# A change to a kernel

A Trainium2 kernel in raw Bass. Each change is traced through the code before it is run; then its result is given, and at the end why.

## The inputs

From the reference program:

~~~python
D_MODEL = 2048
BATCH = 1
SEQ = 256
DEPTH = 1
GDN_HEADS = 8
GDN_HEAD_DIM = 128
GDN_WIDTH = GDN_HEADS * GDN_HEAD_DIM
GDN_CONV = 4
GDN_CHUNK = 64
MOBA_HEADS = 8
MOBA_HEAD_DIM = 128
MOBA_WIDTH = MOBA_HEADS * MOBA_HEAD_DIM
MOBA_BLOCK = 256
MOBA_TOPK = 3
MOBA_Q_CHUNK = 16
REL_BUCKETS = 32
REL_MAX_DIST = 2048
D_FF = ((8 * D_MODEL // 3 + 255) // 256) * 256
PROJ_SPLITS = (GDN_WIDTH,) * 4 + (GDN_HEADS,) * 2 + (MOBA_WIDTH,) * 3 + (D_MODEL,) * 2
D_PROJ = sum(PROJ_SPLITS)
RMS_EPS = 1e-6
NEG_INF = -1e30
DEPTH_2 = 2
N_A = DEPTH_2 // 2
N_B = DEPTH_2 - N_A
A_QK_DIM = 128
A_V_DIM = 2 * A_QK_DIM
A_HEADS = D_MODEL // A_V_DIM
A_WIDTH = A_HEADS * A_V_DIM
B_HEAD_DIM = 128
B_HEADS = D_MODEL // B_HEAD_DIM
B_WIDTH = B_HEADS * B_HEAD_DIM
BLOCK = 128
NEG = -1e30
EPS = 1e-5
DN_ALPHA = (2.0 * DEPTH_2) ** 0.25
DN_BETA = (8.0 * DEPTH_2) ** -0.25
_drawn_inputs = setup_inputs
def setup_inputs(seed=0):
    out = dict(first_inputs(seed))
    for name, value in second_inputs(seed + 1).items():
        if name != "x":
            out[name + "_2"] = value
    return out
def setup_inputs(seed=0):
    import zlib
    import numpy as np
    out = dict(_drawn_inputs(seed))
    spreads = {}
    factors = {'q_norm_w': 4.722,
     'k_norm_w': 4.987,
     'b_mod_2': 5.634,
     'a_lam_q2_2': 2.698,
     'a_lam_k2_2': 8.0,
     'a_subln_g_2': 8.0,
     'kv_b_mod_2': 8.0}
    for name, (base, spread) in spreads.items():
        noise = np.random.default_rng([zlib.crc32(name.encode()), seed]).standard_normal(out[name].shape)
        drawn = base * np.exp(spread * noise) if base else spread * noise
        out[name] = __import__('jax').numpy.asarray(drawn.astype(out[name].dtype))
    for name, factor in factors.items():
        out[name] = (out[name] * factor).astype(out[name].dtype)
    return out
~~~

## The kernel

This version passes the check below. Parts that the changes do not touch are left out, as marked.

~~~python
import math
from contextlib import ExitStack
import numpy as np
import concourse.bass as bass
from concourse import mybir
F32 = mybir.dt.float32
F32R = mybir.dt.float32r
ALU = mybir.AluOpType
ACT = mybir.ActivationFunctionType
AX = mybir.AxisListType
ds = bass.ds
P = 128
T = 256
HALVES = T // P
D = 2048
KD = D // P
H1 = 8
DH = 128
W1 = H1 * DH
# ... lines 20 to 24 left out
COLS = 512
# ... lines 26 to 43 left out
MODS = (6144, 6144, 4096)
MOD_COLS = sum(MODS)
# ... lines 46 to 69 left out
class Chain:
    def __init__(self, engine, sem):
        self.engine, self.sem, self.n = engine, sem, 0
    def inc(self, ins):
        ins.then_inc(self.sem, 1)
        self.n = self.n + 1
    def wait(self):
        self.engine.wait_ge(self.sem, self.n)
# ... lines 78 to 80 left out
def block_kernel(nc, x, norm_mix_w, w_in, conv_w, a_log, dt_bias, gdn_o_norm_w, q_norm_w, k_norm_w,
                 rel_bias, w_branch_gdn, w_branch_moba, w_out, norm_ffn_w, w_ffn_gate, w_ffn_up,
                 w_ffn_down, c_2, w_mod_2, b_mod_2, ln_g_2, ln_b_2, a_w_in_2, a_w_out_2, a_lam_q1_2,
                 a_lam_k1_2, a_lam_q2_2, a_lam_k2_2, a_subln_g_2, kv_w_mod_2, kv_b_mod_2, kv_w_2,
                 kv_b_f_2, b_w_in_2, b_w_out_2, keep_const, early_const, out):
    ctx = ExitStack()
    with ctx:
# ... lines 88 to 103 left out
        gemv_w = place("gemv_w", [P, 2, COLS], F32)
        gemv_acc = place("gemv_acc", [P, COLS], F32)
        gemv_hi = place("gemv_hi", [P, COLS], F32R)
        gemv_row = place("gemv_row", [P, COLS], F32, at[0])
        gemv_lo = place("gemv_lo", [P, COLS], F32R)
# ... lines 109 to 147 left out
        z_sb = half_slot("z_sb", 3, [P, HALVES, W1])
# ... lines 149 to 204 left out
        c_act = small[:, CACT:CACT + KD]
        def sm(col, n=1, p0=0, p1=P):
            return small[p0:p1, col:col + n]
        def over_free(ap, n):
            return ap.unsqueeze(2).broadcast_to([ap.shape[0], ap.shape[1], n])
        def over_heads(ap, n):
            return ap.unsqueeze(1).broadcast_to([ap.shape[0], n, ap.shape[1]])
# ... lines 212 to 216 left out
        spill = nc.dram_tensor("spill", (T, 8 * W1), F32).ap()
# ... lines 218 to 220 left out
        mods = nc.dram_tensor("mods", (MOD_COLS // P, P), F32).ap()
        SPILL_Z, SPILL_QKV, SPILL_GATES = 0, W1, 4 * W1
# ... lines 223 to 232 left out
            ]
            pairs += [(rows[36:36 + KD, 2], by_row(ln_g_2[0])), (rows[36 + KD:36 + 2 * KD, 2], by_row(ln_b_2[0]))]
            for n, v in enumerate((a_lam_q1_2, a_lam_k1_2, a_lam_q2_2, a_lam_k2_2)):
                pairs.append((rows[32 + n:33 + n, 2], v))
            pairs += [
                (sm(ALOG, 1, 32, 32 + H1), a_log[0].unsqueeze(1)), (sm(DTB, 1, 32, 32 + H1), dt_bias[0].unsqueeze(1)),
                (sm(BFC, 1, 0, H3), kv_b_f_2.unsqueeze(1)),
                (sm(RELB, H1, 0, BUCKETS), rel_bias),
            ]
            return pairs
        def halves(ap2d):
            return ap2d.rearrange("(h p) c -> p h c", p=P)
        def sem(name):
            return ctx.enter_context(nc.semaphore(name))
        w_landed = [sem(f"w_landed{s}") for s in range(RING)]
        hi_done, lo_done, w_used = sem("hi_done"), sem("lo_done"), sem("w_used")
        drained = (sem("drainedA"), sem("drainedB"))
# ... lines 250 to 256 stand in the diff
        def signal(name):
            if name not in S:
                S[name] = sem(name)
            return S[name]
        PLAN = [
            ("qkv", 3, 16, 4), ("spill", 8, 16, 0), ("branch", D // COLS, 8, 2), ("w_out", 2, 16, 0),
            ("ffn", FF // COLS, 16, 2), ("down", 2, KF, 0),
            ("v2", 2, 16, 0), ("k2", 2, 16, 4), ("q2", 2, 16, 4), ("g2", 2, 16, 0), ("o2", 2, 16, 0),
# ... lines 265 to 270 stand in the diff
        CUT_AHEAD = {"qkv": 8, "branch": H1 // 2, "ffn": 8, "v2": 8, "o2": 8, "v3": 8, "k3": 8, "o3": 8}
        CUT_IN_BODY = {"branch": 2, "ffn": 2}
        products, unit0, body0, turn0, mod0, cut0 = {}, 0, 0, 0, 0, 0
        for name, bodies, units, turns in PLAN:
            pr = products[name] = Product()
            pr.bodies, pr.units, pr.unit0, pr.body0, pr.ahead0 = bodies, units, unit0, body0, turn0
            pr.turn0, pr.turns = turn0 + TURN_AHEAD.get(name, 0), turns
            pr.mod0, pr.mods = mod0, MOD_IN.get(name, 0)
            pr.cut_ahead0, pr.cut0 = cut0, cut0 + CUT_AHEAD.get(name, 0)
            cut0 = pr.cut0 + bodies * CUT_IN_BODY.get(name, 0)
            unit0, body0, turn0 = unit0 + bodies * units, body0 + bodies, pr.turn0 + bodies * turns
            mod0 += bodies * pr.mods
        UNITS = unit0
        MOD_CHUNKS = MOD_COLS // COLS
        assert mod0 == MOD_CHUNKS
        def mod_part(pr, j, lag):
            part = pr.units // max(pr.mods, 1)
            return j // part if pr.mods and j % part == lag else None
# ... lines 289 to 292 left out
        LV = len(LEVEL_SIZES)
        S2_SLOTS = (3, 9, 15, 21)
        def rest(slots):
            for _ in range(slots):
                yield
        SCORES, PROBS_T, OUTS = (6, 7), 4, 5
        block = ctx.enter_context(nc.Block())
        @block.sync
        def _(sp):
            loads = signal("vectors_in")
            for th in range(HALVES):
                sp.dma_start(xs[:, th], x[0][th * P:(th + 1) * P, :]).then_inc(x_in[th], 16)
                if th == 0:
                    sp.dma_start(keep[:], keep_const[:, 0:KEEP_W]).then_inc(signal("keep_in"), 16)
            for dst, src in vector_rows():
                sp.dma_start(dst, src).then_inc(loads, 16)
            sp.dma_start(early[:], early_const).then_inc(signal("early_in"), 16)
            sp.dma_start(ws_raw[:], w_in[0][:, 4 * W1:4 * W1 + 2 * H1].rearrange("(t p) n -> p t n", p=P)).then_inc(
                signal("ws_in"), 16)
            def load(pr, i, j, w, pair, col):
                if not (isinstance(i, int) and pr.unit0 + i * pr.units + j < RING):
                    sp.wait_ge(lo_done, i * pr.units + (pr.unit0 + j - RING + 1))
                src = w[2 * P * pair:2 * P * (pair + 1), ds(col, COLS)].rearrange("(t p) n -> p t n", p=P)
                sp.dma_start(raw[:, j % RING], src).then_inc(w_landed[j % RING], 16)
            def load_gemv(pr, i, j, w, col):
                if not pr.mods:
                    return
                part = pr.units // pr.mods
                m, k = j // part, j % part
                if k >= KD:
                    return
                n = pr.mod0 + m
# ... lines 325 to 399 stand in the diff
                if bank_read:
                    pe.wait_ge(*bank_read)
                elif not isinstance(n, int) or n >= 2:
                    pe.wait_ge(turn_free, n - 1)
                b = bank[TURN + src.parity]
                for f in range(2):
                    for th in range(HALVES):
                        ins = pe.transpose(b[:, f * T + th * P:f * T + (th + 1) * P], src(f, th), ident)
                ins.then_inc(turned, 1)
            def turn_all(n0, pairs, block_of, bank_read=None):
                for q in range(pairs):
                    def src(f, th, q=q):
                        return block_of(2 * q + f, th)
                    src.parity = (n0 + q) % 2
                    turn(n0 + q, src, bank_read and bank_read(q))
            def turn_stage(pr, i, x):
                pe.wait_ge(drained[x], i * 2 + 2 * (pr.body0 + 1))
                first = pr.turn0 + (2 * x if pr.turns == 4 else 0)
                for q in range(2):
                    def src(f, th, q=q):
                        return stage[:, x, th, (2 * q + f) * P:(2 * q + f + 1) * P]
                    src.parity = (first + q) % 2
                    turn(i * pr.turns + (first + q), src)
            def chunk(pr, i, x, hi, lo, units, between=None):
                if not (isinstance(i, int) and pr.body0 + i == 0):
# ... lines 425 to 440 left out
            def mod_reduce(n):
                pe.wait_ge(gemv_cut, n * 2 + 2)
                pe.matmul(bank[MODB][0:1, :], ones_r[:, 0:1], gemv_hi[:], start=True, stop=False)
                pe.matmul(bank[MODB][0:1, :], ones_r[:, 0:1], gemv_lo[:], start=False, stop=True).then_inc(mod_sum, 1)
            def mod_due(pr, i, j):
                m = mod_part(pr, j, 5)
                if m is not None and not (isinstance(i, int) and i * pr.mods + pr.mod0 + m == 0):
                    mod_reduce(i * pr.mods + (pr.mod0 + m - 1))
                if pr is products["q2"] and i == 0 and j == 5:
                    mod_reduce(MOD_CHUNKS - 1)
            def plain_body(name, i, hi, lo, between=None):
# ... lines 452 to 456 left out
                chunk(pr, i, 0, hi, lo, pr.units // 2, due)
                chunk(pr, i, 1, hi, lo, pr.units // 2, due)
            def plain(name, hi, lo):
                with pe.Fori(0, products[name].bodies) as i:
                    plain_body(name, i, hi, lo)
            def turned_body(name, i, hi, lo, before=None, between=None):
                pr = products[name]
                def due(j):
                    if j == 3 and before:
                        turn_stage(before, before.bodies - 1, 1)
                    elif j == 3 and not (isinstance(i, int) and i == 0):
# ... lines 468 to 494 left out
            with pe.Fori(1, pr.bodies) as i:
# ... lines 496 to 524 left out
            def delta_group(hg):
# ... lines 526 to 536 left out
                def kq(b, first, th):
                    tok = slice(th * P, (th + 1) * P)
                    for h in range(HG):
                        ins = pe.matmul(bank[b][:, h * P:(h + 1) * P], conv_out[:, H1 + HG * hg + h, tok],
                                        conv_out[:, first + HG * hg + h, tok], start=True, stop=True)
# ... lines 542 to 563 left out
                for lv in range(1, LV):
                    last, n, done = lv == LV - 1, 10 * hg + 2 * (lv - 1), 18 * hg + 4 * (lv - 1)
# ... lines 566 to 577 left out
                    if last:
# ... lines 579 to 636 left out
            for _ in mixer:
# ... lines 638 to 682 left out
            def branch_body(i):
                def due(j):
                    if j == 1 and not (isinstance(i, int) and i == 0):
                        turn_mixed(i - 1)
                chunk(pr, i, 0, ya_hi, ya_lo, pr.units // 2, due)
                chunk(pr, i, 1, yb_hi, yb_lo, pr.units // 2)
            branch_body(0)
            with pe.Fori(1, pr.bodies) as i:
# ... lines 691 to 711 left out
            turning_x("w_out", mix_hi, mix_lo, "ffn")
            pr = products["ffn"]
            def ffn_body(i):
                def due(j):
                    mod_due(pr, i, j)
                    if j == 3 and not (isinstance(i, int) and i == 0):
                        turn_stage(pr, i - 1, 1)
                chunk(pr, i, 0, u2_hi, u2_lo, pr.units // 2, due)
                chunk(pr, i, 1, u2_hi, u2_lo, pr.units // 2, due)
            ffn_body(0)
            with pe.Fori(1, pr.bodies) as i:
# ... lines 723 to 794 left out
            pe.wait_ge(mod_copied, MOD_CHUNKS)
# ... lines 796 to 831 left out
        @block.scalar
        def _(act):
# ... lines 834 to 840 left out
            def body(name, i, drain, between=None, limit=UNITS, finish=None):
                pr = products[name]
                half = pr.units // 2
                for j in range(pr.units):
# ... lines 845 to 847 left out
                    if finish and j == pr.units - 2:
                        finish()
                    if not isinstance(i, int) or pr.unit0 + i * pr.units + RING + j < limit:
                        split(pr, i, j)
                    if j % half == half - 1 and not (finish and j == pr.units - 1):
# ... lines 853 to 858 left out
            def mod_copy(n):
# ... lines 860 to 862 left out
                dst = mods[ds(n * 4, 4), :].rearrange("r c -> (r c)").unsqueeze(0)
                act.dma_start(dst, gemv_row[0:1, :]).then_inc(mod_stored, 16)
            def mod_due(pr, i, j):
                m = mod_part(pr, j, 7)
                if m is not None and not (isinstance(i, int) and i * pr.mods + pr.mod0 + m == 0):
                    mod_copy(i * pr.mods + (pr.mod0 + m - 1))
                if pr is products["q2"] and i == 0 and j == 7:
                    mod_copy(MOD_CHUNKS - 1)
# ... lines 871 to 895 left out
            act.activation(c_act, cols[:, C_VEC:C_VEC + KD], ACT.Silu).then_inc(signal("c_ready"), 1)
# ... lines 897 to 910 left out
            def qkv_body(i):
                def between(j):
                    if not isinstance(i, int):
# ... lines 914 to 919 left out
            with act.Fori(1, products["qkv"].bodies) as i:
                qkv_body(i)
            def spill_drain(pr, i, x):
# ... lines 923 to 925 left out
                first = (2 * i + x) * COLS
                func = ACT.Silu if first < SPILL_QKV else ACT.Copy if first < SPILL_GATES else ACT.Sigmoid
# ... lines 928 to 930 left out
                act.dma_start(halves(spill[:, first:first + COLS]), stage[:, x]).then_inc(out_sem, 16)
# ... lines 932 to 1003 left out
            def delta_group(hg):
# ... lines 1005 to 1036 left out
                else:
# ... lines 1038 to 1040 left out
                    act.dma_start(z_sb[:], halves(spill[:, SPILL_Z:SPILL_Z + W1])).then_inc(signal("z_in"), 16)
# ... lines 1042 to 1056 left out
            for _ in mixer:
# ... lines 1058 to 1093 left out
            act.dma_start(gates[:], halves(spill[:, SPILL_GATES:8 * W1])).then_inc(signal("gates_in"), 16)
# ... lines 1095 to 1098 left out
            with act.Fori(1, pr.bodies) as i:
# ... lines 1100 to 1107 left out
            for i in range(2):
                def between(j, i=i):
                    for c in chunks_due(products["w_out"], i, j):
                        u2_high(c)
                body("w_out", i, nothing, between)
# ... lines 1113 to 1131 left out
            with act.Fori(1, pr.bodies - 1) as i:
                body("ffn", i, silu_gate, lambda j: hidden_high(j, i - 1))
            last = pr.bodies - 1
            body("ffn", last, silu_gate, lambda j: hidden_high(j, last - 1), finish=lambda: hidden_high(4, last))
            def mod_rows_in(n):
                r0, r1 = ((0, 48), (48, 128))[n]
                act.wait_ge(mod_stored, 16 * ((r1 * P) // COLS))
                act.dma_start(mod_rows[0:r1 - r0, :], mods[r0:r1, :]).then_inc(signal("mod_rows_in"), 16)
# ... lines 1140 to 1174 left out
            def turned_product(name, dst, scale, before=None):
                pr = products[name]
                for i in range(pr.bodies):
                    def between(j, i=i):
                        if i:
                            second_half(j, pr, i - 1, dst, scale)
                        elif before:
# ... lines 1182 to 1193 left out
            def ln_weights(layer):
                act.dma_start(lng_bc[layer][:], bc_vector(ln_g_2[layer:layer + 1])).then_inc(signal("ln_in"), 16)
                act.dma_start(lnb_bc[layer][:], bc_vector(ln_b_2[layer:layer + 1])).then_inc(signal("ln_in"), 16)
            def layer_tail(name, p, layer, extra=None):
                pr = products[name]
                act.dma_start(gate_bc[:], bc_vector(mods.rearrange("r c -> (r c)")[
                    layer * MODS[0] + 2 * D:layer * MODS[0] + 3 * D].unsqueeze(0))).then_inc(signal("gate_in"), 16)
                act.dma_start(gate_bias[:], bc_vector(b_mod_2[layer:layer + 1, 2 * D:3 * D])).then_inc(signal("gate_in"), 16)
                for n in range(8):
                    hi_of_turn(pr.ahead0 + n, n % 2, operand_of[p][0][:, 2 * n:2 * n + 2])
                if layer:
                    ln_weights(layer)
                def row_sums(c):
                    act.wait_ge(signal("x_mixed"), 8 * layer + 2 * c + 2)
                    for th in range(HALVES):
                        part = slice(c * COLS, (c + 1) * COLS)
                        act.activation(ln_tmp[layer][:, th, part], xs[:, th, part], ACT.Copy,
# ... lines 1211 to 1219 left out
                own.link(act.activation(ln_tmp[layer][:, 0, D - 1:D], sm(E5, 1), ACT.Sqrt, bias=sm(E5, 1)))
                row_sums(3)
                act.wait_ge(signal("row_sums"), 8 * (layer + 1))
                act.wait_ge(signal("mean"), layer + 1)
                for th in range(HALVES):
                    own.link(act.activation(ln_tmp[layer][:, th], xs[:, th], ACT.Square, bias=sm(RCP + 2 + th),
# ... lines 1226 to 1263 left out
            with act.Fori(0, products["v2"].bodies) as i:
# ... lines 1265 to 1288 left out
                body("v3", i, value_drain, between)
            act.wait_ge(signal("forget_arg"), 1)
            own.link(act.activation(zf_sb[0:H3, 0], zf_sb[0:H3, 0], ACT.Exp))
            act.activation(zf_sb[0:H3, 0], zf_sb[0:H3, 0], ACT.Ln, bias=1.0).then_inc(signal("forget_log"), 1)
            act.wait_ge(signal("f_ready"), 1)
            act.dma_start(f_scr, zf_sb[0:H3, 0]).then_inc(signal("f_stored"), 16)
            turned_product("k3", k_t, 1.0)
            act.wait_ge(signal("f_stored"), 16)
            act.wait_ge(signal("x_weighted"), HALVES)
            act.dma_start(f_rows[:], bc_rows(f_scr, H3)).then_inc(signal("f_in"), 16)
            turned_product("q3", q_f, SCALE, (products["k3"], 1, k_t, 1.0))
            gate_product("g3", "f", products["q3"], DH, 1)
            layer_tail("o3", "f", 1)
        @block.vector
        def _(dve):
            own = Chain(dve, dve_own)
            def split(pr, i, j):
# ... lines 1306 to 1321 stand in the diff
            def to_stage(pr, i, x):
                dve.tensor_copy(stage[:, x, 1], acc[x][1][:]).then_inc(drained[x], 1)
            def lo_of_turn(n, parity, dst, hi, scale_col=None):
                dve.wait_ge(turn_hi, n + 1)
                b = bank[TURN + parity]
                if scale_col is None:
                    dve.tensor_tensor(dst, b[:].rearrange("p (f t) -> p f t", f=2), hi.bitcast(F32), ALU.subtract).then_inc(
                        turn_free, 1)
                    return
                for f in range(2):
                    ins = dve.scalar_tensor_tensor(out=dst[:, f], in0=b[:, f * T:(f + 1) * T],
                                                   scalar=cols[:, scale_col + f:scale_col + f + 1],
                                                   in1=hi[:, f].bitcast(F32), op0=ALU.mult, op1=ALU.subtract)
                ins.then_inc(turn_free, 1)
            def los_of_stage(pr, i, x, dst, hi):
                for q in range(2):
                    at_ = ds(i * 4 + 2 * q, 2)
# ... lines 1339 to 1357 left out
            dve.tensor_tensor(ws_lo[:, :, 0:H1], ws_raw[:, :, 0:H1], ws_hi[:, :, 0:H1].bitcast(F32), ALU.subtract)
            dve.tensor_tensor(ws_lo[:, :, 32:32 + H1], ws_raw[:, :, H1:2 * H1], ws_hi[:, :, 32:32 + H1].bitcast(F32),
                              ALU.subtract).then_inc(signal("ws_split"), 1)
            for n in range(8):
                lo_of_turn(n, n % 2, u_lo[:, 2 * n:2 * n + 2], u_hi[:, 2 * n:2 * n + 2], MIX_W + 2 * n)
            for j in range(RING):
                dve.wait_ge(hi_done, j + 1)
                dve.tensor_tensor(w_lo[:, j], raw[:, j], w_hi[:, j].bitcast(F32), ALU.subtract).then_inc(lo_done, 1)
            TAPS = 4
            LINKS = 4 * (TAPS - 1)
            def conv_pair(pr, i, q):
# ... lines 1369 to 1371 left out
                for tap in range(TAPS - 1, -1, -1):
                    s = TAPS - 1 - tap
                    for f in range(2):
# ... lines 1375 to 1378 left out
                            ins = dve.tensor_scalar(dst, src, w, None, ALU.mult)
                        else:
                            ins = dve.scalar_tensor_tensor(out=dst[:, s:T], in0=src[:, 0:T - s], scalar=w, in1=dst[:, s:T],
                                                           op0=ALU.mult, op1=ALU.add)
                    if s < TAPS - 1:
                        own.link(ins)
                ins.then_inc(turn_free, 1)
            def conv_before(j, i):
                for q, at_ in ((2, 4), (3, 5)):
                    if j == at_:
                        conv_pair(products["qkv"], i, q)
            def qkv_body(i):
                def between(j):
                    if not isinstance(i, int):
                        conv_before(j, i - 1)
                    for q, at_ in ((0, 12), (1, 13)):
                        if j == at_:
# ... lines 1396 to 1401 stand in the diff
                qkv_body(i)
            own.n = links + products["qkv"].bodies * LINKS - LINKS // 2
            hd = slice(32, 32 + H1)
            four = "p (h c) -> p h c"
            def delta_net():
                logits = bank[SPARE][hd, 0:T]
                dve.wait_ge(signal("logits"), 1)
                dve.tensor_scalar(gates8[hd, 0], logits, sm(DTB, 1, 32, 40), 0.0, ALU.add, ALU.min).then_inc(
                    signal("logits_read"), 1)
                dve.tensor_scalar(gates8[hd, 1], logits, sm(DTB, 1, 32, 40), 0.0, ALU.add, ALU.max).then_inc(
                    signal("logits_read"), 1)
                dve.wait_ge(signal("logits_read"), 2)
                dve.tensor_tensor(gates8[hd, 0], gates8[hd, 0], gates8[hd, 1], ALU.subtract).then_inc(signal("softplus_arg"), 1)
                yield from rest(2)
                dve.wait_ge(signal("softplus_log"), 1)
                own.link(dve.tensor_tensor(gates8[hd, 1], gates8[hd, 1], gates8[hd, 0], ALU.add))
                own.link(dve.tensor_scalar(gates8[hd, 1], gates8[hd, 1], sm(NEGA, 1, 32, 40), -1.0, ALU.mult, ALU.mult))
                dve.wait_ge(signal("early_in"), 16)
                own.link(dve.tensor_tensor_scan(gates8[hd, 2], early[hd, RESET:RESET + T], gates8[hd, 1], 0.0, ALU.mult, ALU.add))
                by_chunk = gates8[hd, 2].rearrange("h (n c) -> h n c", c=CHUNK)
                dve.tensor_tensor(gates8[hd, 3].rearrange("h (n c) -> h n c", c=CHUNK),
                                  by_chunk[:, :, CHUNK - 1:CHUNK].broadcast_to([H1, T // CHUNK, CHUNK]), by_chunk,
                                  ALU.subtract).then_inc(signal("g_summed"), 1)
# ... lines 1425 to 1443 left out
                def squares(th):
                    dve.wait_ge(signal("o_sq"), th + 1)
                    dve.tensor_reduce(sm(SS + th * H1, H1), o_sq[:], AX.X, ALU.add).then_inc(signal("o_ss"), 1)
# ... lines 1447 to 1457 left out
                def squares_b(th):
                    dve.wait_ge(signal("qkb_sq"), th + 1)
                    dve.tensor_reduce(sm(MX + th * 2 * H1, 2 * H1), sq_b[:], AX.X, ALU.add).then_inc(signal("qkb_ss"), 1)
# ... lines 1461 to 1492 left out
            def delta_group(hg):
# ... lines 1494 to 1497 left out
                for th in range(HALVES):
                    own.link(dve.tensor_tensor(decay[:, th], g_rows[:, :, th * P:(th + 1) * P],
                                               over_free(per_token(th, 1, hg), P), ALU.subtract))
# ... lines 1501 to 1535 left out
                for th in range(HALVES):
                    own.link(level(0, th))
                    dve.tensor_tensor(inv_t[:, th], over_heads(ident, HG), l_level[:, th], ALU.subtract).then_inc(
# ... lines 1539 to 1548 left out
                def update(x, th, bk):
                    dve.tensor_tensor(x[:, th], x[:, th], bank[bk][:].rearrange(four, h=HG), ALU.subtract).then_inc(
                        signal("inv_updated"), 1)
                for lv in range(1, LV):
                    last, n = lv == LV - 1, 9 * hg + 2 * (lv - 1)
                    yield from rest(2)
                    if not last:
# ... lines 1556 to 1560 left out
                    if last:
# ... lines 1562 to 1568 left out
                    if not last:
# ... lines 1570 to 1585 left out
                for n in range(1, T // CHUNK):
# ... lines 1587 to 1590 left out
                    dve.tensor_tensor(v_new[rr, th], u_gdn[rr, th], bank[4][rr].rearrange(four, h=HG),
                                      ALU.subtract).then_inc(signal("v_new"), 1)
                    if n < T // CHUNK - 1:
# ... lines 1594 to 1596 left out
                        own.link(dve.tensor_tensor(state[:, new], state[:, old], end.broadcast_to([P, HG, DH]), ALU.mult))
                        yield from rest(2)
                        dve.wait_ge(signal("kv_sum"), 3 * hg + n + 1)
                        dve.tensor_tensor(state[:, new], state[:, new], bank[5][:].rearrange(four, h=HG), ALU.add).then_inc(
# ... lines 1601 to 1613 left out
            for _ in mixer:
# ... lines 1615 to 1629 left out
            def yb_low(h):
                dve.wait_ge(signal("yb_high"), h + 1)
                dve.tensor_tensor(yb_lo[:, h], bank[TURN + h % 2][:, 0:T], yb_hi[:, h].bitcast(F32), ALU.subtract).then_inc(
# ... lines 1633 to 1644 left out
            def branch_drain(pr, i, x):
# ... lines 1646 to 1648 left out
                if x == 1:
                    dve.wait_ge(drained[1], i * 2 + 2 * (pr.body0 + 1))
                    for th in range(HALVES):
                        dve.tensor_tensor(stage[:, 0, th], stage[:, 0, th], stage[:, 1, th], ALU.add).then_inc(
# ... lines 1653 to 1657 left out
            with dve.Fori(1, pr.bodies - 1) as i:
# ... lines 1659 to 1664 left out
            body("branch", products["branch"].bodies - 1, branch_drain,
                 lambda j: mixed_low(j, products["branch"].bodies - 2), finish=last_mixed)
            def add_to_x(pr, i, x):
                for th in range(HALVES):
                    c = xs[:, th, ds(i * (2 * COLS) + x * COLS, COLS)]
                    dve.tensor_tensor(c, c, acc[x][th][:], ALU.add).then_inc(drained[x], 1)
# ... lines 1671 to 1677 left out
            for i in range(2):
                def between(j, i=i):
                    for c in chunks_due(products["w_out"], i, j):
                        u2_low(c)
                def last_of_x():
                    pr = products["w_out"]
# ... lines 1684 to 1686 left out
                body("w_out", i, add_to_x, between, finish=last_of_x if i else None)
# ... lines 1688 to 1703 left out
            with dve.Fori(1, pr.bodies - 1) as i:
                body("ffn", i, times_gate, lambda j: hidden_low(j, i - 1))
            last = pr.bodies - 1
            def last_hidden(pr=pr):
                dve.wait_ge(w_used, pr.unit0 + pr.bodies * pr.units)
                times_gate(pr, last, 1)
                hidden_low(4, last)
            body("ffn", last, times_gate, lambda j: hidden_low(j, last - 1), finish=last_hidden)
            def mod_columns(n):
                r0, r1 = ((0, 48), (48, 128))[n]
                dve.wait_ge(signal("modc_sum"), n + 1)
                if n == 0:
                    own.link(dve.tensor_tensor(modc[:, 0:48], bank[SPARE][:, 0:48], cols[:, B_MOD:B_MOD + 48], ALU.add))
                    dve.tensor_scalar(modc[:, KD:2 * KD], modc[:, KD:2 * KD], 1.0, None, ALU.add).then_inc(signal("modc_ready"), 1)
                    dve.wait_ge(signal("modc_ready"), 1)
                    return
                own.inc(dve.tensor_tensor(modc[:, 48:96], bank[SPARE][:, 0:48], cols[:, B_MOD + 48:B_MOD + 96], ALU.add))
                own.link(dve.tensor_tensor(modc[:, 96:128], bank[SPARE][:, 48:80], cols[:, KV_B:KV_B + 32], ALU.add))
                for c in (48, 96):
                    shift, scale, part = modc[:, c:c + KD], modc[:, c + KD:c + 2 * KD], sm(MX, KD)
                    own.link(dve.tensor_scalar(scale, scale, 1.0, None, ALU.add))
                    own.link(dve.tensor_tensor(part, scale, cols[:, LN_B:LN_B + KD], ALU.mult))
                    own.link(dve.tensor_tensor(shift, shift, part, ALU.add))
                    own.link(dve.tensor_tensor(scale, scale, cols[:, LN_G:LN_G + KD], ALU.mult))
            def v3_operand():
                pr = products["v3"]
                for m in range(4):
                    q = 2 * m
                    dve.wait_ge(turned, pr.ahead0 + q + 1)
                    for f in range(2):
                        k = 2 * q + f
                        ins = dve.tensor_scalar(h_stage(q)[:, f], bank[TURN][:, f * T:(f + 1) * T],
                                                modc[:, 96 + KD + k:96 + KD + k + 1], modc[:, 96 + k:96 + k + 1], ALU.mult, ALU.add)
                    ins.then_inc(signal("h_block"), 1)
                    for c in (q - 1, q) if m < 3 else (q - 1, q, q + 1):
                        if c >= 0:
                            dve.wait_ge(turn_hi, pr.cut_ahead0 + c + 1)
                            dve.tensor_tensor(s_lo[:, 2 * c:2 * c + 2], h_stage(c), s_hi[:, 2 * c:2 * c + 2].bitcast(F32),
                                              ALU.subtract).then_inc(turn_free, 1)
            def h_pair(pr, n, q):
# ... lines 1744 to 1746 left out
                for f in range(2):
                    k = 2 * q + f
                    ins = dve.tensor_scalar(stage[:, x, 0, f * T:(f + 1) * T], bank[TURN + x][:, f * T:(f + 1) * T],
                                            modc[:, c + KD + k:c + KD + k + 1], modc[:, c + k:c + k + 1], ALU.mult, ALU.add)
                ins.then_inc(signal("h_block"), 1)
            def h_low(pr, q, hi, lo):
                dve.wait_ge(turn_hi, pr.cut_ahead0 + q + 1)
                dve.tensor_tensor(lo[:, 2 * q:2 * q + 2], stage[:, q % 2, 0].rearrange("p (f t) -> p f t", f=2),
                                  hi[:, 2 * q:2 * q + 2].bitcast(F32), ALU.subtract).then_inc(turn_free, 1)
# ... lines 1756 to 1762 left out
            for i in range(2):
# ... lines 1764 to 1776 left out
                body("down", i, add_to_x, between, finish=last_of_x if i else None)
            def plain(name, drain):
                with dve.Fori(0, products[name].bodies) as i:
# ... lines 1780 to 1782 left out
            def residual_drain(pr, i, x):
# ... lines 1784 to 1787 left out
                for th in range(HALVES):
                    c = xs[:, th, ds(i * (2 * COLS) + x * COLS, COLS)]
                    dve.scalar_tensor_tensor(out=c, in0=c, scalar=ALPHA, in1=stage[:, x, th], op0=ALU.mult,
                                             op1=ALU.add).then_inc(signal("x_mixed"), 1)
            def layer_tail(name, p, layer, extra=None):
# ... lines 1793 to 1796 left out
                dve.wait_ge(signal("gate_in"), 32 * (layer + 1))
                own.link(dve.tensor_tensor(gate_bc[:], gate_bc[:], gate_bias[:], ALU.add))
# ... lines 1799 to 1801 left out
                for i in range(pr.bodies):
                    body(name, i, residual_drain, lambda j, i=i: extra and extra(i, j),
                         finish=last_of_x if i == pr.bodies - 1 else None)
                dve.wait_ge(signal("row_sums"), 8 * (layer + 1))
                own.link(dve.tensor_reduce(sm(RCP + 2, HALVES), sm(RCP + 8, 8).rearrange("p (t c) -> p t c", t=HALVES), AX.X, ALU.add))
                dve.tensor_scalar(sm(RCP + 2, HALVES), sm(RCP + 2, HALVES), -1.0 / D, None, ALU.mult).then_inc(signal("mean"), 1)
                dve.wait_ge(signal("mean"), layer + 1)
                if layer:
                    dve.wait_ge(signal("ln_in"), 32 * (layer + 1))
                    for th in range(HALVES):
                        own.inc(dve.scalar_tensor_tensor(out=x_last[:, th], in0=xs[:, th], scalar=sm(RCP + 2 + th),
                                                         in1=lng_bc[1][:], op0=ALU.add, op1=ALU.mult))
                for th in range(HALVES):
                    dve.wait_ge(signal("root_ln"), HALVES * layer + th + 1)
                    own.link(dve.reciprocal(sm(RR + th), sm(RR + th)))
                    if layer == 0:
                        for c in range(4):
                            part = slice(c * COLS, (c + 1) * COLS)
                            dve.tensor_scalar(xs[:, th, part], xs[:, th, part], sm(RCP + 2 + th), sm(RR + th), ALU.add,
                                              ALU.mult).then_inc(signal("ln_out"), 1)
                        continue
                    for half in range(2):
                        part = slice(half * D // 2, (half + 1) * D // 2)
                        dve.scalar_tensor_tensor(out=x_last[:, th, part], in0=x_last[:, th, part], scalar=sm(RR + th),
                                                 in1=lnb_bc[1][:, part], op0=ALU.mult, op1=ALU.add).then_inc(
# ... lines 1827 to 1829 left out
            def shifted_x(th):
                return dve.tensor_tensor(xs[:, th], xs[:, th], lnb_bc[0][:], ALU.add)
            def alibi(a):
# ... lines 1833 to 1837 left out
                dve.scalar_tensor_tensor(out=s[:, 0:P], in0=dist[:, P:T], scalar=slope, in1=b[:, 0:P], op0=ALU.mult, op1=ALU.add)
                dve.scalar_tensor_tensor(out=s[:, P:3 * P], in0=dist[:], scalar=slope, in1=b[:, P:3 * P], op0=ALU.mult,
                                         op1=ALU.add).then_inc(signal("d_biased"), 1)
                dve.wait_ge(signal("d_biased"), a + 1)
                maxima("d", a, s)
            def difference(h):
# ... lines 1844 to 1849 left out
                for n, part in enumerate((slice(0, P), slice(P, 3 * P))):
                    ins = dve.scalar_tensor_tensor(out=p1[:, part], in0=p2[:, part], scalar=sm(RCP + c + 2 + n),
                                                   in1=p1[:, part], op0=ALU.mult, op1=ALU.add)
# ... lines 1853 to 1860 left out
            def decayed(h):
# ... lines 1862 to 1865 left out
                dve.scalar_tensor_tensor(out=s[:, 0:P], in0=b[:, 0:P], scalar=sm(FCOL + h), in1=f_rows[:, h, 0:P],
                                         op0=ALU.add, op1=ALU.subtract)
                dve.scalar_tensor_tensor(out=s[:, P:3 * P], in0=b[:, P:3 * P], scalar=sm(FCOL + H3 + h), in1=f_rows[:, h],
                                         op0=ALU.add, op1=ALU.subtract).then_inc(signal("f_biased"), 1)
# ... lines 1870 to 1910 left out
            own.link(dve.tensor_tensor(sm(LAM), sm(LAM + 1), sm(LAM), ALU.subtract))
            own.link(dve.tensor_scalar(sm(LAM), sm(LAM), -LAM_INIT, None, ALU.add))
# ... lines 1913 to 1919 left out
            def o2_due(i, j):
# ... lines 1921 to 1926 left out
                if i == 0 and j == 9:
                    dve.wait_ge(signal("ws_high"), 2)
                    dve.tensor_tensor(ws2_lo[:, :, 0:H3], ws2_raw[:], ws2_hi[:, :, 0:H3].bitcast(F32), ALU.subtract).then_inc(
# ... lines 1930 to 1944 left out
            own.inc(dve.tensor_scalar(zf_sb[0:H3, 0], z, sm(BFC, 1, 0, H3), 0.0, ALU.add, ALU.max))
            own.link(dve.tensor_scalar(zf_sb[0:H3, 1], z, sm(BFC, 1, 0, H3), 0.0, ALU.add, ALU.min))
            dve.tensor_tensor(zf_sb[0:H3, 0], zf_sb[0:H3, 1], zf_sb[0:H3, 0], ALU.subtract).then_inc(signal("forget_arg"), 1)
            dve.wait_ge(signal("forget_log"), 1)
            own.link(dve.tensor_tensor(zf_sb[0:H3, 1], zf_sb[0:H3, 1], zf_sb[0:H3, 0], ALU.subtract))
            dve.tensor_tensor_scan(zf_sb[0:H3, 0], keep[0:H3, ONES:ONES + 1].broadcast_to([H3, T]), zf_sb[0:H3, 1], 0.0,
                                   ALU.mult, ALU.add).then_inc(signal("f_ready"), 1)
# ... lines 1952 to 1966 left out
_INS = ["x", "norm_mix_w", "w_in", "conv_w", "a_log", "dt_bias", "gdn_o_norm_w", "q_norm_w", "k_norm_w", "rel_bias",
        "w_branch_gdn", "w_branch_moba", "w_out", "norm_ffn_w", "w_ffn_gate", "w_ffn_up", "w_ffn_down", "c_2", "w_mod_2",
        "b_mod_2", "ln_g_2", "ln_b_2", "a_w_in_2", "a_w_out_2", "a_lam_q1_2", "a_lam_k1_2", "a_lam_q2_2", "a_lam_k2_2",
        "a_subln_g_2", "kv_w_mod_2", "kv_b_mod_2", "kv_w_2", "kv_b_f_2", "b_w_in_2", "b_w_out_2"]
# ... lines 1971 to 1985 left out
~~~

## The check

Each version is built for the chip and then run in the instruction-level simulator with its race detector on. The run must end, and the outputs must be finite and agree with the reference within bounds. A version can fail by a data race, a semaphore race, a deadlock, NaN or inf, wrong values, a read of memory that it has not written, or a refusal by the build. The simulator fills memory that was never written with NaN and refuses most reads of bytes that still belong to an earlier tile.

## Change 1, to the kernel above

~~~diff
--- before.py
+++ after.py
@@ -250,7 +250,7 @@
         turned, turn_hi, turn_free = sem("turned"), sem("turn_hi"), sem("turn_free")
         x_in = (sem("x_in0"), sem("x_in1"))
         gemv_landed = (sem("gemv_landed0"), sem("gemv_landed1"))
-        gemv_scaled, gemv_cut = sem("gemv_scaled"), sem("gemv_cut")
+        gemv_cut = sem("gemv_cut")
         gemv_step, mod_sum, mod_copied, mod_stored = sem("gemv_step"), sem("mod_sum"), sem("mod_copied"), sem("mod_stored")
         act_own, dve_own = sem("act_own"), sem("dve_own")
         S = {}
@@ -265,6 +265,7 @@
             ("v3", 2, 16, 0), ("k3", 2, 16, 4), ("q3", 2, 16, 4), ("g3", 2, 16, 0), ("o3", 2, 16, 0),
         ]
         TURN_AHEAD = {"qkv": 8, "branch": H1 // 2 + H1, "ffn": 8, "v2": 8, "o2": 8, "v3": 8, "k3": 8, "o3": 8}
+        GEMV_LAG = 2
         MOD_IN = {"qkv": 1, "spill": 1, "w_out": 1, "ffn": 1, "down": 2, "v2": 1, "k2": 1}
         class Product:
             pass
@@ -325,75 +326,77 @@
                 if not (isinstance(i, int) and (n + i * pr.mods) * KD + k < 2):
                     sp.wait_ge(gemv_step, i * (pr.mods * KD) + (n * KD + k - 1))
                 sp.dma_start(gemv_w[:, k % 2], w[k * P:(k + 1) * P, ds(col + m * COLS, COLS)]).then_inc(gemv_landed[k % 2], 16)
-            def wide_body(pr, i, w, col, mod_w=None, mod_col=None):
+            def gemv_of(pr, i, mod_w, mod_col):
+                def issue(j):
+                    load_gemv(pr, i, j, mod_w, mod_col)
+                return issue
+            def tail_of(pr, gemv):
+                def issue(j):
+                    gemv(pr.units - GEMV_LAG + j)
+                return issue
+            def gemv_behind(j, gemv, tail):
+                if j >= GEMV_LAG:
+                    gemv(j - GEMV_LAG)
+                elif tail:
+                    tail(j)
+            def wide_body(pr, i, w, col, gemv, tail):
                 half = pr.units // 2
                 for j in range(pr.units):
                     load(pr, i, j, w, j % half, col + (j // half) * COLS)
-                    load_gemv(pr, i, j, mod_w, mod_col)
+                    gemv_behind(j, gemv, tail)
+            def two_weights(pr, i, pair, gemv, tail):
+                for j in range(pr.units):
+                    load(pr, i, j, pair[2 * j // pr.units][0], j % (pr.units // 2), i * COLS)
+                    gemv_behind(j, gemv, tail)
             pr = products["qkv"]
-            wide_body(pr, 0, w_in[0], 0, w_mod_2[0], 0)
+            gemv0 = gemv_of(pr, 0, w_mod_2[0], 0)
+            wide_body(pr, 0, w_in[0], 0, gemv0, None)
             with sp.Fori(1, pr.bodies) as i:
-                wide_body(pr, i, w_in[0], i * 2 * COLS, w_mod_2[0], i * COLS)
+                wide_body(pr, i, w_in[0], i * 2 * COLS, gemv_of(pr, i, w_mod_2[0], i * COLS),
+                          tail_of(pr, gemv_of(pr, i - 1, w_mod_2[0], (i - 1) * COLS)))
+            last = tail_of(pr, gemv_of(pr, pr.bodies - 1, w_mod_2[0], (pr.bodies - 1) * COLS))
             pr = products["spill"]
-            wide_body(pr, 0, w_in[0], 3 * W1, w_mod_2[0], pr.mod0 * COLS)
+            wide_body(pr, 0, w_in[0], 3 * W1, gemv_of(pr, 0, w_mod_2[0], pr.mod0 * COLS), last)
             with sp.Fori(1, pr.bodies) as i:
-                wide_body(pr, i, w_in[0], i * 2 * COLS + 3 * W1 + 2 * H1, w_mod_2[0], i * COLS + pr.mod0 * COLS)
+                wide_body(pr, i, w_in[0], i * 2 * COLS + 3 * W1 + 2 * H1, gemv_of(pr, i, w_mod_2[0], i * COLS + pr.mod0 * COLS),
+                          tail_of(pr, gemv_of(pr, i - 1, w_mod_2[0], (i - 1) * COLS + pr.mod0 * COLS)))
+            last = tail_of(pr, gemv_of(pr, pr.bodies - 1, w_mod_2[0], (pr.bodies - 1 + pr.mod0) * COLS))
             pr = products["branch"]
-            with sp.Fori(0, pr.bodies) as i:
-                for j in range(pr.units):
-                    w = (w_branch_gdn, w_branch_moba)[2 * j // pr.units][0]
-                    load(pr, i, j, w, j % (pr.units // 2), i * COLS)
+            none = gemv_of(pr, 0, None, None)
+            two_weights(pr, 0, (w_branch_gdn, w_branch_moba), none, last)
+            with sp.Fori(1, pr.bodies) as i:
+                two_weights(pr, i, (w_branch_gdn, w_branch_moba), none, None)
+            last = None
             pr = products["w_out"]
             for i in range(pr.bodies):
                 layer, chunk = divmod(pr.mod0 + i, MODS[0] // COLS)
-                wide_body(pr, i, w_out[0], i * 2 * COLS, w_mod_2[layer], chunk * COLS)
+                gemv = gemv_of(pr, i, w_mod_2[layer], chunk * COLS)
+                wide_body(pr, i, w_out[0], i * 2 * COLS, gemv, last)
+                last = tail_of(pr, gemv)
             pr = products["ffn"]
-            with sp.Fori(0, pr.bodies) as i:
-                for j in range(pr.units):
-                    w = (w_ffn_gate, w_ffn_up)[2 * j // pr.units][0]
-                    load(pr, i, j, w, j % (pr.units // 2), i * COLS)
-                    load_gemv(pr, i, j, w_mod_2[1], i * COLS + (pr.mod0 * COLS - MODS[0]))
+            first = pr.mod0 * COLS - MODS[0]
+            two_weights(pr, 0, (w_ffn_gate, w_ffn_up), gemv_of(pr, 0, w_mod_2[1], first), last)
+            with sp.Fori(1, pr.bodies) as i:
+                two_weights(pr, i, (w_ffn_gate, w_ffn_up), gemv_of(pr, i, w_mod_2[1], i * COLS + first),
+                            tail_of(pr, gemv_of(pr, i - 1, w_mod_2[1], (i - 1) * COLS + first)))
+            last = tail_of(pr, gemv_of(pr, pr.bodies - 1, w_mod_2[1], (pr.bodies - 1) * COLS + first))
             for name, w, col0 in (
                 ("down", w_ffn_down[0], 0), ("v2", a_w_in_2[0], 2 * D), ("k2", a_w_in_2[0], D), ("q2", a_w_in_2[0], 0),
                 ("g2", a_w_in_2[0], 3 * D), ("o2", a_w_out_2[0], 0), ("v3", kv_w_2, D), ("k3", kv_w_2, 0),
                 ("q3", b_w_in_2[0], 0), ("g3", b_w_in_2[0], D), ("o3", b_w_out_2[0], 0),
             ):
                 pr = products[name]
-                with sp.Fori(0, pr.bodies) as i:
-                    wide_body(pr, i, w, i * 2 * COLS + col0, kv_w_mod_2,
-                              i * (pr.mods * COLS) + (pr.mod0 * COLS - MODS[0] - MODS[1]))
+                first = pr.mod0 * COLS - MODS[0] - MODS[1]
+                wide_body(pr, 0, w, col0, gemv_of(pr, 0, kv_w_mod_2, first), last)
+                with sp.Fori(1, pr.bodies) as i:
+                    wide_body(pr, i, w, i * 2 * COLS + col0, gemv_of(pr, i, kv_w_mod_2, i * (pr.mods * COLS) + first),
+                              tail_of(pr, gemv_of(pr, i - 1, kv_w_mod_2, (i - 1) * (pr.mods * COLS) + first)))
+                last = tail_of(pr, gemv_of(pr, pr.bodies - 1, kv_w_mod_2, (pr.bodies - 1) * (pr.mods * COLS) + first))
             for n in range(2 * HALVES):
                 th, part = n // 2, slice(n % 2 * D // 2, (n % 2 + 1) * D // 2)
                 sp.wait_ge(signal("x_out"), n + 1)
                 sp.dma_start(out[0][th * P:(th + 1) * P, part], x_last[:, th, part]).then_inc(signal("stored"), 16)
             sp.wait_ge(signal("stored"), 16 * 2 * HALVES)
-        @block.gpsimd
-        def _(pool):
-            pool.wait_ge(signal("c_ready"), 1)
-            def gemv_chunk(i):
-                for k in range(KD):
-                    pool.wait_ge(gemv_landed[k % 2], i * (8 * KD) + 16 * (k // 2 + 1))
-                    c_k = c_act[:, k:k + 1].broadcast_to([P, COLS])
-                    if k == 0:
-                        if not isinstance(i, int):
-                            pool.wait_ge(gemv_cut, i * 2)
-                        ins = pool.tensor_tensor(gemv_acc[:], gemv_w[:, 0], c_k, ALU.mult)
-                    else:
-                        pool.tensor_tensor(gemv_w[:, k % 2], gemv_w[:, k % 2], c_k, ALU.mult).then_inc(gemv_scaled, 1)
-                        pool.wait_ge(gemv_scaled, i * (KD - 1) + k)
-                        pool.wait_ge(gemv_step, i * KD + k)
-                        if k == KD - 1:
-                            if not isinstance(i, int):
-                                pool.wait_ge(mod_stored, i * 16)
-                            pool.tensor_tensor(gemv_hi[:], gemv_acc[:], gemv_w[:, k % 2], ALU.add).then_inc(gemv_cut, 1)
-                            pool.wait_ge(gemv_cut, i * 2 + 1)
-                        ins = pool.tensor_tensor(gemv_acc[:], gemv_acc[:], gemv_w[:, k % 2], ALU.add)
-                    ins.then_inc(gemv_step, 1)
-                pool.wait_ge(gemv_step, i * KD + KD)
-                pool.tensor_tensor(gemv_lo[:], gemv_acc[:], gemv_hi[:].bitcast(F32), ALU.subtract).then_inc(gemv_cut, 1)
-            gemv_chunk(0)
-            with pool.Fori(1, MOD_CHUNKS) as i:
-                gemv_chunk(i)
         @block.tensor
         def _(pe):
             def turn(n, src, bank_read=None):
@@ -1306,16 +1309,47 @@
                 s = j % RING
                 dve.wait_ge(hi_done, i * pr.units + (pr.unit0 + RING + j + 1))
                 dve.tensor_tensor(w_lo[:, s], raw[:, s], w_hi[:, s].bitcast(F32), ALU.subtract).then_inc(lo_done, 1)
+            def gemv(pr, i, j):
+                if not pr.mods:
+                    return
+                part = pr.units // pr.mods
+                m, k = j // part, j % part
+                if k >= KD:
+                    return
+                n = pr.mod0 + m
+                c_k, w_k = c_act[:, k:k + 1], gemv_w[:, k % 2]
+                dve.wait_ge(gemv_landed[k % 2], i * (pr.mods * 8 * KD) + (n * 8 * KD + 16 * (k // 2 + 1)))
+                if k == 0:
+                    if not (isinstance(i, int) and i * pr.mods + n == 0):
+                        dve.wait_ge(gemv_cut, i * (pr.mods * 2) + 2 * n)
+                    dve.tensor_scalar(gemv_acc[:], w_k, c_k, None, ALU.mult).then_inc(gemv_step, 1)
+                    return
+                dve.wait_ge(gemv_step, i * (pr.mods * KD) + (n * KD + k))
+                if k == KD - 1:
+                    if not (isinstance(i, int) and i * pr.mods + n == 0):
+                        dve.wait_ge(mod_stored, i * (pr.mods * 16) + 16 * n)
+                    dve.scalar_tensor_tensor(out=gemv_hi[:], in0=w_k, scalar=c_k, in1=gemv_acc[:], op0=ALU.mult,
+                                             op1=ALU.add).then_inc(gemv_cut, 1)
+                dve.scalar_tensor_tensor(out=gemv_acc[:], in0=w_k, scalar=c_k, in1=gemv_acc[:], op0=ALU.mult,
+                                         op1=ALU.add).then_inc(gemv_step, 1)
+                if k == KD - 1:
+                    dve.wait_ge(gemv_step, i * (pr.mods * KD) + (n * KD + KD))
+                    dve.wait_ge(gemv_cut, i * (pr.mods * 2) + (2 * n + 1))
+                    dve.tensor_tensor(gemv_lo[:], gemv_acc[:], gemv_hi[:].bitcast(F32), ALU.subtract).then_inc(gemv_cut, 1)
             def body(name, i, drain, between=None, limit=UNITS, finish=None):
                 pr = products[name]
                 half = pr.units // 2
                 for j in range(pr.units):
                     if between:
                         between(j)
-                    if finish and j == pr.units - 2:
+                    ending = finish and j == pr.units - 2
+                    if ending:
+                        gemv(pr, i, j)
                         finish()
                     if not isinstance(i, int) or pr.unit0 + i * pr.units + RING + j < limit:
                         split(pr, i, j)
+                    if not ending:
+                        gemv(pr, i, j)
                     if j % half == half - 1 and not (finish and j == pr.units - 1):
                         dve.wait_ge(w_used, i * pr.units + (pr.unit0 + j + 1))
                         drain(pr, i, j // half)
@@ -1396,6 +1430,7 @@
                             conv_pair(products["qkv"], i, q)
                 body("qkv", i, to_stage, between)
             links = own.n
+            dve.wait_ge(signal("c_ready"), 1)
             qkv_body(0)
             with dve.Fori(1, products["qkv"].bodies) as i:
                 own.n = i * LINKS + (links - LINKS // 2)
~~~

### Trace

**1. The hunks, in order.**
- Semaphores: `gemv_scaled` goes, `gemv_cut` stays.
- `GEMV_LAG = 2` is added.
- Sync queue: the load of gemv row-block k is issued two units later, and the last two of a body go through `tail` into the next body. Several loops peel body 0. Touches `gemv_w` slots k%2, `gemv_landed`, `gemv_step`.
- The whole GpSimd block goes, with its waits on `c_ready`, `gemv_landed`, `gemv_cut`, `gemv_scaled`, `gemv_step` and `mod_stored`.
- Vector: a new `gemv` inside `body` writes `gemv_acc`, `gemv_hi` and `gemv_lo`; in a finishing body the call for `units - 2` precedes `finish()`.
- Vector: `dve.wait_ge(signal("c_ready"), 1)` before `qkv_body(0)`.

**2. Chunk count.** Mods times bodies: qkv 3, spill 8, w_out 2, ffn 11 (FF = 5632), down 4, v2 2, k2 2, total 32 = 16384/512. `mod0` starts are 0, 3, 11, 13, 24, 28, 30. The column offsets agree: ffn `first` = 13·512 − 6144 = 512, and down `first` = 24·512 − 12288 = 0.

**3. Lagged loads.** With 16 units, `gemv_behind` at j = 2..15 issues k = 0..13. The next body's j = 0, 1 call `tail`, giving 16 − 2 + j = 14, 15. In a loop the tail uses `i - 1` and the matching column. Across products `last` carries it: qkv to spill, spill into branch body 0, each w_out body to the next, w_out to ffn, ffn to down, down through k2 to q2. After branch `last = None` is right, since branch has no mods. For down, units = 44 and part = 22: k = 0..15 is issued at j = 2..17 and 24..39, and the tail gives k = 20, 21, which `if k >= KD` drops. All 512 loads are issued once, in order.

**4. Landing counts.** Each parity gets 8 loads a chunk, 128 increments. The wait is `n * 8 * KD + 16 * (k // 2 + 1)`. For n = 0: k = 0 waits 16, k = 2 waits 32, k = 14 waits 128; for n = 1, k = 0 it is 144. Could two loads share a semaphore in flight? Load k waits `gemv_step` ≥ n·16 + k − 1, so the step for k − 2 is done, and that step waited for the previous load of the same parity to land in full. The Trainium skill's DMA page warns of shared semaphores; only one load per parity is in flight here.

**5. Does the lag cause a deadlock?** Vector issues split of unit RING + j, then gemv j. That split needs load RING + j. Before it, sync must issue gemv loads up to RING + j − 3, the last of which waits for steps 0..RING + j − 5. Vector has done 0..j − 1 by then, so RING ≤ 4 is needed. RING's own line is left out. However, `raw[:, j % RING]` and `w_landed[j % RING]` use j within the body while the unit counts run on, so RING should divide 8, 16 and 44, and 4 is the largest that does. At RING = 4, load j + 4 needs steps through j − 1, which are just done. It closes with no slack.

**6. First trips.** Loads 0..3 take no `lo_done` wait; gemv loads 0 and 1 follow loads 2 and 3, also without waiting. Load 4 waits `lo_done` ≥ 1, met by Vector's four initial splits. Gemv load 2 waits step 1, from gemv 0, which follows split of unit 4, already loaded. `c_ready` comes from ScalarE's Silu, ahead of its `qkv_body`; the lines between are partly omitted.

**7. Last trips and finish.** Gemv 14 needs load 16 (next body's j = 0), gated by split of unit 12: long done. At the finish Vector has done gemv 14 and splits through 17, so every tensor unit of the ending product has its low part. ScalarE reaches its own finish after split 17; load 17 follows gemv load 14, which needs step 12. `last_hidden` can therefore get `w_used` and `hidden_high(4, last)`. Gemv 15 at j = 15 needs load 17. No cycle appears.

**8. Vector waiting on ScalarE.** ScalarE is now held nearer to Vector: with gemv through j − 1 done it can still pass its split j. Do the `between(j)` hooks wait for something later? Of the printed pairs, `hidden_high(j, i - 1)` and `hidden_low(j, i - 1)` use the same j, and ScalarE's hook stands before its split j. `mod_stored` ≥ 16n is waited at k = 15, while `mod_copy(n - 1)` runs at ScalarE's j = 7. Tensor `mod_reduce(n - 1)` at j = 5 needs `gemv_cut` = 2n, finished in the previous chunk. Hooks left out are not judged.

**9. Buffer hazards.** At k = 0 the accumulator write waits `gemv_cut` ≥ 2n, after the old low part read it. Each later step waits `gemv_step` ≥ n·16 + k, the explicit wait the skill's VectorE page requires for a same-engine read after write. At k = 15, `gemv_hi` and `gemv_lo` are rewritten after `mod_stored` ≥ 16n, which follows the tensor reads through `mod_sum` and `mod_copied`. The low part waits both `gemv_step` = n·16 + 16 and `gemv_cut` = 2n + 1.

**10. The dropped middle wait.** The old code waited on `gemv_cut` between the high part and the last accumulate; now the accumulate directly follows. Is that a race? It overwrites `gemv_acc` while the high part may still be reading it. Both are on VectorE, a strict FIFO, with the same access pattern, and each element is read by the first before the second reaches it; two-port modes are for single-source operations. Sync's reload of slot 1 is released by the second instruction alone; the passing `lo_of_turn` likewise signals only its last of two reads before the bank is reused. The detector's treatment of the write after read remains a small risk.

**11. Operands and values.** `c_k` is a [P, 1] fp32 scalar, inputs are fp32 in SBUF, all at partition 0, so the different-quadrant hang does not apply. VectorE already writes F32R in `split`. The result is w·c + acc in the same k order; high and low parts come from identical arithmetic. `gemv_w` is no longer overwritten with products, so reading it twice at k = 15 is sound.

**12. Weighing.** No fault follows from the printed lines. The riskiest new access is the in-place `gemv_acc` write right after the high part reads it; the tightest order is step 5's, closed by the `gemv_step` wait of k − 1 with a ring of four. The forecast is a pass, with remaining risk in omitted hooks.

Verdict before the run: it passes the check (chance of passing: 79 in 100).

### Result

The version passed the check. It also gave the right result on a Trainium2 chip.

## Why change 1 passed

A near version deadlocked:

~~~text
DeadlockException: Deadlock detected!
simulate(): machine quiescent with 10 timeline(s) still parked — deadlock:
  Core 0: ACT waits for SP, SP waits for DVE, DVE waits for ACT.
  The program has branches, so an instruction said to be still to come may never run.
  Core 0: ACT is stuck at I-14095 (EventSemaphore, just before kernel.py:843): w_landed3 (Sem103) is 960 and must be >= 976. SP I-995 (DMACopy, kernel.py:317) would add 16, but comes 1 instruction after I-993, where SP is stuck; 109 more instructions would add to it.
[cut]
~~~

From that version to this one:

~~~diff
--- before.py
+++ after.py
@@ -1343,9 +1343,12 @@
                     if between:
                         between(j)
-                    if finish and j == pr.units - 2:
+                    ending = finish and j == pr.units - 2
+                    if ending:
+                        gemv(pr, i, j)
                         finish()
                     if not isinstance(i, int) or pr.unit0 + i * pr.units + RING + j < limit:
                         split(pr, i, j)
-                    gemv(pr, i, j)
+                    if not ending:
+                        gemv(pr, i, j)
                     if j % half == half - 1 and not (finish and j == pr.units - 1):
                         dve.wait_ge(w_used, i * pr.units + (pr.unit0 + j + 1))
~~~

The riskiest place is the last unit pairs of a product, where Vector's `finish()` can wait for ScalarE while Sync waits for a gemv step. The line that keeps it right is the `gemv(pr, i, j)` before `finish()`.

Take w_out body 1. The call `body("w_out", i, nothing, between)` gives ScalarE no finish, so it must pass the split at j = 15. Units before ffn are 48 + 128 + 32 + 32 = 240, so with a ring of four that split needs unit 243, the 61st load on slot 3: 61 × 16 = 976, exactly the message's wait against 960.

Sync issues that load after ffn's first gemv load, which waits `gemv_step` ≥ 13·16 − 1 = 207. In the near version Vector enters `finish()` at j = 14 with k = 0..13 done, 206 steps. The message gives the ring: ACT waits for SP, SP for DVE, DVE for ACT. Vector's own wait is likely inside `last_of_x`, whose waits are left out. Running gemv 14 first makes 207 and releases Sync. The rule comes from the code: an in-order queue must not wait for a partner before the step that partner needs. The message confirms it.

The trace in hindsight. The forecast was right. Step 5's count, with step 8's remark that ScalarE passes split j once gemv through j − 1 is done, covers the decisive order. Step 7 is false where it says "ScalarE reaches its own finish after split 17": the w_out call has no finish, so ScalarE must pass split 19 of that body (unit 243), needing gemv 14, not only step 12. Step 7 thus missed the reason for the early `gemv`. The ring of four in step 5 was inferred; 976 fits it. Steps 6 and 8 rested partly on left-out hooks. The pass settles the detector's view of step 10's write after read and the hooks under the simulator; the chip run gave right results.

To carry over. When work that releases another queue is moved into a loop with an early `finish`, count the releases made before `finish` and compare them with what the engine it waits for still needs, including an engine that has no finish of its own in that product.
